# A change to a kernel

A Trainium2 kernel in raw Bass. Each change is traced through the code before it is run; then its result is given, and at the end why.

## The inputs

From the reference program:

~~~python
D_MODEL = 1024
BATCH = 1
SEQ = 256
DEPTH = 1
CHUNK = 64
ROPE_THETA = 10000.0
NORM_EPS = 1e-6
MLA_HEADS = 8
MLA_Q_LORA = 384
MLA_KV_LORA = 256
MLA_NOPE = 128
MLA_ROPE = 64
MLA_V = 128
MLA_QK = MLA_NOPE + MLA_ROPE
MLA_Q_BLOCK = 128
DSA_HEADS = 8
DSA_HEAD_DIM = 128
IDX_HEADS = 8
IDX_HEAD_DIM = 64
IDX_ROPE = 32
DSA_TOPK_MAX = 256
DSA_Q_BLOCK = 16
N_BRANCHES = 2
IN_SPLIT_SIZES = (
    MLA_Q_LORA,
    MLA_KV_LORA,
    MLA_ROPE,
    3 * DSA_HEADS * DSA_HEAD_DIM,
    IDX_HEADS * IDX_HEAD_DIM,
    IDX_HEAD_DIM,
    IDX_HEADS,
    N_BRANCHES * D_MODEL,
)
D_IN = (MLA_Q_LORA + MLA_KV_LORA + MLA_ROPE + 3 * DSA_HEADS * DSA_HEAD_DIM
        + IDX_HEADS * IDX_HEAD_DIM + IDX_HEAD_DIM + IDX_HEADS + N_BRANCHES * D_MODEL)
N_EXPERTS = 32
MOE_TOP_K = 4
D_EXPERT = 1024
SWIGLU_LIMIT = 7.0
SWIGLU_ALPHA = 1.702
MOE_BLOCK = 128
kernel_name = "hybrid_mla_dsa_gated_moe_block"
_drawn_inputs = setup_inputs
def setup_inputs(seed: int = 0) -> dict:
    key = jax.random.key(seed)
    ks = jax.random.split(key, 20)
    def w(k, shape, fan_in):
        return jax.random.normal(k, shape, jnp.float32) * (fan_in ** -0.5)
    def gain(k, shape):
        return 1.0 + 0.05 * jax.random.normal(k, shape, jnp.float32)
    def bias(k, shape, scale=0.01):
        return scale * jax.random.normal(k, shape, jnp.float32)
    L = DEPTH
    return {
        "x": jax.random.normal(ks[0], (BATCH, SEQ, D_MODEL), jnp.float32),
        "norm_attn_g": gain(ks[1], (L, D_MODEL)),
        "w_in": w(ks[2], (L, D_MODEL, D_IN), D_MODEL),
        "q_lora_g": gain(ks[3], (L, MLA_Q_LORA)),
        "kv_lora_g": gain(ks[4], (L, MLA_KV_LORA)),
        "w_uq": w(ks[5], (L, MLA_Q_LORA, MLA_HEADS * MLA_QK), MLA_Q_LORA),
        "w_uk": w(ks[6], (L, MLA_KV_LORA, MLA_HEADS * MLA_NOPE), MLA_KV_LORA),
        "w_uv": w(ks[7], (L, MLA_KV_LORA, MLA_HEADS * MLA_V), MLA_KV_LORA),
        "w_o_mla": w(ks[8], (L, MLA_HEADS * MLA_V, D_MODEL), MLA_HEADS * MLA_V),
        "w_o_dsa": w(ks[9], (L, DSA_HEADS * DSA_HEAD_DIM, D_MODEL), DSA_HEADS * DSA_HEAD_DIM),
        "b_gate": bias(ks[10], (L, N_BRANCHES * D_MODEL), 0.1),
        "w_out": w(ks[11], (L, D_MODEL, D_MODEL), D_MODEL),
        "norm_ffn_g": gain(ks[12], (L, D_MODEL)),
        "w_router": w(ks[13], (L, D_MODEL, N_EXPERTS), D_MODEL),
        "b_router": bias(ks[14], (L, N_EXPERTS)),
        "w_gate_up": w(ks[15], (L, N_EXPERTS, D_MODEL, 2 * D_EXPERT), D_MODEL),
        "b_gate_up": bias(ks[16], (L, N_EXPERTS, 2 * D_EXPERT)),
        "w_down": w(ks[17], (L, N_EXPERTS, D_EXPERT, D_MODEL), D_EXPERT),
        "b_down": bias(ks[18], (L, N_EXPERTS, D_MODEL)),
        "norm_final_g": gain(ks[19], (D_MODEL,)),
    }
def setup_inputs(seed=0):
    import zlib
    import numpy as np
    out = dict(_drawn_inputs(seed))
    spreads = {}
    factors = {'q_lora_g': 2.893, 'b_gate_up': 8.0, 'b_down': 8.0}
    for name, (base, spread) in spreads.items():
        noise = np.random.default_rng([zlib.crc32(name.encode()), seed]).standard_normal(out[name].shape)
        drawn = base * np.exp(spread * noise) if base else spread * noise
        out[name] = __import__('jax').numpy.asarray(drawn.astype(out[name].dtype))
    for name, factor in factors.items():
        out[name] = (out[name] * factor).astype(out[name].dtype)
    return out
~~~

## The kernel

This version passes the check below. Parts that the changes do not touch are left out, as marked.

~~~python
import concourse.bass as bass
from concourse import mybir
from contextlib import ExitStack
D_MODEL = 1024
SEQ = 256
CHUNK = 64
NORM_EPS = 1e-6
ROPE_THETA = 10000.0
HEADS = 8
HD = 128
Q_LORA = 384
KV_LORA = 256
MLA_ROPE = 64
MLA_QK = HD + MLA_ROPE
IDX_HEADS = 8
IDX_DIM = 64
IDX_ROPE = 32
TOP_K = SEQ // 4
N_EXPERTS = 32
MOE_TOP_K = 4
D_EXPERT = 1024
SWIGLU_LIMIT = 7.0
SWIGLU_ALPHA = 1.702
P = 128
T = SEQ // P
KD = D_MODEL // P
COLS = 512
W_LAT = Q_LORA + KV_LORA + MLA_ROPE
W_IDX = IDX_HEADS * IDX_DIM + IDX_DIM + IDX_HEADS
C_QKV = W_LAT
C_IDX = C_QKV + 3 * HEADS * HD
C_GATE = C_IDX + W_IDX
D_IN = C_GATE + 2 * D_MODEL
LATC = W_LAT // 2
IDXC = W_IDX // 2
SLOTS = 64
ASSIGNED = SEQ * MOE_TOP_K
MAX_EXTRA = (ASSIGNED - 1) // SLOTS
EXTRA_COLS = 16
assert MAX_EXTRA < EXTRA_COLS
MASKED = -(2.0 ** 100)
TAKEN = -(2.0 ** 127)
RING = 6
RINGW = 4096
CONST = {}
_at = 0
for _name, _w in (("ident", P), ("cos_d", T * HD), ("sin_d", T * HD), ("cos_m", T * MLA_ROPE),
                  ("sin_m", T * MLA_ROPE), ("cos_i", T * IDX_ROPE), ("sin_i", T * IDX_ROPE),
                  ("chunk_mask", 3 * P), ("before", P), ("ones", P), ("slot_no", SLOTS),
                  ("extra_base", EXTRA_COLS), ("extra_no", EXTRA_COLS), ("row_of", 4 * SLOTS)):
    CONST[_name] = (_at, _w)
    _at += _w
CONST_W = _at
def hybrid_block_kernel(nc, x, norm_attn_g, w_in, q_lora_g, kv_lora_g, w_uq, w_uk, w_uv, w_o_mla, w_o_dsa,
                        b_gate, w_out, norm_ffn_g, w_router, b_router, w_gate_up, b_gate_up, w_down,
                        b_down, norm_final_g, consts, out):
    fp32 = mybir.dt.float32
    i32 = mybir.dt.int32
    ALU = mybir.AluOpType
    ACT = mybir.ActivationFunctionType
    AX = mybir.AxisListType.X
    x_v = x.rearrange("b (t p) d -> p (b t) d", p=P)
    out_v = out.rearrange("b (t p) d -> p (b t) d", p=P)
    w_in_v = w_in.rearrange("a (k p) n -> p (a k) n", p=P)
    uq_v = w_uq.rearrange("a (k p) (h c) -> p (a k) h c", p=P, c=MLA_QK)
    uk_v = w_uk.rearrange("a (k p) n -> p (a k) n", p=P)
    uv_v = w_uv.rearrange("a (k p) n -> p (a k) n", p=P)
    oa_v = w_o_mla.rearrange("a (k p) n -> p (a k) n", p=P)
    ob_v = w_o_dsa.rearrange("a (k p) n -> p (a k) n", p=P)
    wo_v = w_out.rearrange("a (k p) n -> p (a k) n", p=P)
    wr_v = w_router.rearrange("a (k p) n -> p (a k) n", p=P)
    gu_v = w_gate_up.rearrange("a e (h p k) n -> (a e) h p k n", h=2, k=4)
    dn_v = w_down.rearrange("a e (h p k) n -> (a e) h p k n", h=2, k=4)
    bgu_v = b_gate_up.rearrange("a e (n c) -> (a e) n c", c=COLS)
    bdn_v = b_down.rearrange("a e n -> (a e) n")
    READER = {"lat0": "lat01", "lat1": "lat11", "idx0": "idx01", "idx1": "idx11", "uqn": "qn3", "uqr": "qr1",
              "ukv": "vm11"}
    READER.update({f"qkv{c}": (f"qk{c}1" if c < 4 else f"v{c - 4}1") for c in range(6)})
    READER.update({f"gate{c}": f"gate{c}1" for c in range(4)})
    READER.update({f"{u}{c}": f"{n}{c}1" for u, n in (("oa", "ya"), ("ob", "yb"), ("wo", "xo")) for c in range(2)})
    UNITS = list(READER)
    DMAS = {"uqn": 3, "uqr": 3, "ukv": 2}
    NU = len(UNITS)
    loaded = [0] * RING
    UNIT = {}
    for n, name in enumerate(UNITS):
        s = n % RING
        loaded[s] += 16 * DMAS.get(name, 1)
        UNIT[name] = (s, loaded[s], UNITS[n - RING] if n >= RING else None)
    LOADS, PLACES, PERIOD = 6, 9, 3
    GU_LOADS = 4
    freed = [(NU + j) % RING for j in range(RING)]
    SPARE_A, SPARE_B, SPARE_C = RING, RING + 1, RING + 2
    ORDER = freed[0:3] + [SPARE_A, SPARE_B] + freed[3:] + [SPARE_C]
    LAST_FRONT = {s: READER[UNITS[NU - RING + j]] for j, s in enumerate(freed)}
    tiles = [f"hT{t}{q}" for t in range(T) for q in range(2)]
    tiles += [f"lat{c}{t}" for c in range(2) for t in range(T)]
    tiles += [f"idx{c}{t}" for c in range(2) for t in range(T)]
    tiles += [f"{n}{t}" for t in range(T) for n in ("cqT", "ckvT")]
    tiles += [f"qn{g}" for g in range(4)] + [f"qr{t}" for t in range(T)] + [f"kn{g}" for g in range(4)]
    tiles += [f"vm{c}{t}" for c in range(2) for t in range(T)]
    tiles += [f"qiT{t}" for t in range(T)] + ["kiT"] + [f"qrT{t}" for t in range(T)]
    tiles += [f"raw{t}{g}" for t in range(T) for g in range(4)]
    QK = [(c, t) for c in range(4) for t in range(T)]
    for n in range(len(QK) + 1):
        if n < len(QK):
            tiles.append("qk%d%d" % QK[n])
        if n:
            tiles.append("qkT%d%d" % QK[n - 1])
    NH = 2 * HEADS
    BETWEEN = {1 + 2 * n: ("v", n // T, n % T) for n in range(2 * T)}
    BETWEEN.update({HEADS + 3 + n: ("gate", n // T, n % T) for n in range(4 * T)})
    for s in range(NH + 3):
        tiles += [f"s{s}"] * (s < NH) + [f"pT{s - 2}"] * (2 <= s < NH + 2) + [f"o{s - 3}"] * (s >= 3)
        if s in BETWEEN:
            tiles.append("%s%d%d" % BETWEEN[s])
    tiles += [f"{n}{c}{t}" for n in ("ya", "yb") for c in range(2) for t in range(T)]
    tiles += ["mT00", "mT01", "xo00", "mT10", "mT11", "xo10", "xo01", "nT00", "nT01", "xo11"]
    tiles += ["logits", "nT10", "nT11", "rank", "count", "gT"]
    NBANK = 8
    ROUTING = {"logits": 7, "nT10": 4, "nT11": 5, "rank": 5, "count": 4, "gT": 6}
    TILE, USES = {}, [0] * NBANK
    for n, name in enumerate(tiles):
        b = ROUTING.get(name, n % NBANK)
        TILE[name] = (b, USES[b])
        USES[b] += 1
    with ExitStack() as ctx:
        def sb(name, cols, parts=P, dt=fp32):
            return ctx.enter_context(nc.sbuf_tensor(name, [parts, cols], dt))
        def sem(name):
            return ctx.enter_context(nc.semaphore(name))
        ring = [sb(f"ring{s}", RINGW) for s in range(RING)]
        cst = sb("cst", CONST_W)
        resid = sb("resid", T * D_MODEL)
        hT_m = sb("hT_m", KD * SEQ)
        mem_q = sb("mem_q", 2048)
        mem_k = sb("mem_k", 2048)
        mem_v = sb("mem_v", 2048)
        mem_qn = sb("mem_qn", 2048)
        mem_qr = sb("mem_qr", 1024)
        mem_kv = sb("mem_kv", 4096)
        mem_lt = sb("mem_lt", 1280)
        roped = sb("roped", 3 * COLS)
        rot_a = sb("rot_a", COLS)
        rot_b = sb("rot_b", COLS)
        att = sb("att", 7 * 3 * P)
        kr_pad = sb("kr_pad", T * 3 * MLA_ROPE)
        ki_pad = sb("ki_pad", T * 3 * IDX_DIM)
        krT = sb("krT", 2 * SEQ)
        score = sb("score", 3 * P)
        sel_mask = sb("sel_mask", 3 * P)
        top8 = sb("top8", 8)
        wi = sb("wi", T * IDX_HEADS)
        ssq, msq, root, rstd = [sb(n, 5 * T) for n in ("ssq", "msq", "root", "rstd")]
        N_ATT, N_LAT, N_FFN, N_OUT = 0, T, 3 * T, 4 * T
        negmax = sb("negmax", T * NH)
        psums = sb("psums", T * NH)
        rsum = sb("rsum", T * NH)
        table_i = sb("table_i", 2 * EXTRA_COLS, 1, i32)
        def const(name, t=None):
            a, w = CONST[name]
            if t is None:
                return cst[:, a:a + w]
            w //= T
            return cst[:, a + t * w:a + (t + 1) * w]
        ident = const("ident")
        X = resid[:, :].rearrange("p (t d) -> p t d", t=T)
        HT = hT_m[:, :].rearrange("p (k n) -> p k n", k=KD)
        H = mem_q[:, :].rearrange("p (t d) -> p t d", t=T)
        QI = mem_q[:, 0:1024].rearrange("p (g n) -> p g n", g=4)
        QT = mem_q[:, :].rearrange("p (h n) -> p h n", h=HEADS)
        IDX = mem_k[:, 0:T * W_IDX].rearrange("p (t d) -> p t d", t=T)
        KI = mem_k[:, 1280:1280 + 2 * SEQ].rearrange("p (e n) -> p e n", e=2)
        KT = mem_k[:, :].rearrange("p (h n) -> p h n", h=HEADS)
        gain_ffn = mem_k[:, 0:D_MODEL]
        gain_out = mem_lt[:, 0:D_MODEL]
        LAT = mem_v[:, 0:T * W_LAT].rearrange("p (t d) -> p t d", t=T)
        VD = mem_v[:, :].rearrange("p (t d) -> p t d", t=T)
        MG = VD
        HN = VD
        QN = mem_qn[:, :].rearrange("p (h n) -> p h n", h=HEADS)
        lora_gain = mem_qr[:, 0:Q_LORA + KV_LORA]
        QR = mem_qr[:, :].rearrange("p (g n) -> p g n", g=4)
        gain_attn = mem_kv[:, 0:D_MODEL]
        KN = mem_kv[:, 0:2048].rearrange("p (h n) -> p h n", h=HEADS)
        VM = mem_kv[:, 2048:4096].rearrange("p (t d) -> p t d", t=T)
        G = mem_kv[:, :].rearrange("p (t d) -> p t d", t=T)
        gate_bias = [mem_qr[:, 0:COLS], mem_qr[:, COLS:2 * COLS], mem_lt[:, 0:COLS], mem_lt[:, COLS:2 * COLS]]
        LT = mem_lt[:, :].rearrange("p (k n) -> p k n", k=5)
        KR = krT[:, :].rearrange("p (e n) -> p e n", e=2)
        S = [att[:, 3 * P * b:3 * P * (b + 1)] for b in range(2)]
        PR = [att[:, 3 * P * (2 + b):3 * P * (3 + b)] for b in range(3)]
        PT = [att[:, 3 * P * (5 + b):3 * P * (6 + b)] for b in range(2)]
        RELU = [att[:, COLS * b:COLS * (b + 1)] for b in range(2)]
# ... lines 195 to 197 left out
        XG = att[:, 512:1024]
        XGT = att[:, 1024:1536].rearrange("p (k s) -> p k s", k=4)
        GC = att[:, 1536:2048]
        AC = att[:, 2048:2560]
        junk = att[:, 1536:2560]
        SG = roped[:, 0:512]
        Y_0 = roped[:, 0:512]
        ACT_T = roped[:, 512:1024].rearrange("p (k s) -> p k s", k=4)
        BIAS = [roped[:, 1024:1536], rot_a[:, :], att[:, 0:512]]
        Y = rot_b[:, :]
        PGT = mem_qr[:, 0:512].rearrange("p (h n) -> p h n", h=2)
        GP = mem_qr[:, 512:640].rearrange("p (t s) -> p t s", t=T)
        PG = mem_qr[:, 640:1024].rearrange("p (t s) -> p t s", t=T)
# ... lines 211 to 213 left out
        def by_te(ap):
            return ap.rearrange("p (t e) -> p t e", t=T)
        TE = T * N_EXPERTS
        LGE, CH, GT_, R1, DX, IX, U2, VG = [krT[:, n * TE:(n + 1) * TE] for n in range(8)]
        _r = [0]
        def small(cols):
            _r[0] += cols
            return score[:, _r[0] - cols:_r[0]]
        LPAD, LREP = [small(T * (N_EXPERTS + MOE_TOP_K)) for _ in range(2)]
        REP = small(T * 8)
        nmx, gs, grs, W1, GW = [small(T) for _ in range(5)]
        NB, EXTRA_END, EXTRA_AT = [small(N_EXPERTS) for _ in range(3)]
        assert _r[0] <= 3 * P
        ET = GC
        ER = sel_mask[:, 0:EXTRA_COLS + 1]
# ... lines 229 to 232 left out
        bank = [ctx.enter_context(nc.psum_tensor(f"bank{b}", [P, COLS], fp32)) for b in range(NBANK)]
        BG, BL, BY, BM = bank[4], bank[5], bank[6], bank[7]
        def ps(name):
            return bank[TILE[name][0]]
# ... lines 237 to 291 left out
        pgT_ps = sem("pgT_ps")
        pgT_sb = sem("pgT_sb")
        acc_done = sem("acc_done")
        place_loaded = unit_loaded + [sem(f"spare_loaded{j}") for j in range(PLACES - RING)]
# ... lines 296 to 300 left out
        def wait_full(eng, name):
            b, n = TILE[name]
            eng.wait_ge(psum_full[b], n + 1)
        def wait_sb(eng, name):
            b, n = TILE[name]
            eng.wait_ge(psum_emptied[b], n + 1)
        def emptied(name):
            return psum_emptied[TILE[name][0]]
        def full(name):
            return psum_full[TILE[name][0]]
        def loads_landed(m, r, j):
            n = LOADS * r + j
            s = ORDER[n % PLACES]
            each = 16 if whole[s] is not None else 32
            before = loaded[s] if s < RING else 0
            return s, before + each * (n // PLACES + 1) + each * 2 * m
        def over_extra(eng, prepare, item, n_extra):
            with eng.If(n_extra > 0):
                prepare()
                with eng.Fori(0, MAX_EXTRA) as q:
                    with eng.If(q < n_extra):
                        item(q)
        def over_extra_by_period(eng, prepare, item, n_extra):
            m0, r0 = divmod(N_EXPERTS, PERIOD)
            with eng.If(n_extra > 0):
                prepare()
                with eng.Fori(0, MAX_EXTRA // PERIOD) as g:
                    for k in range(PERIOD):
                        dm, r = divmod(r0 + k, PERIOD)
                        with eng.If(g * PERIOD + k < n_extra):
                            item(g + (m0 + dm), r, g * PERIOD + k)
        def load_n_extra(eng):
            eng.wait_ge(table, 1)
            return eng.value_load(table_i[0:1, EXTRA_COLS:EXTRA_COLS + 1], min_val=0, max_val=MAX_EXTRA)
        def row(v):
            return v.rearrange("a n -> (a n)").partition_broadcast(P)
        def tok(t):
            return slice(t * P, (t + 1) * P)
        @block.sync
        def _(sp):
            def load(name, parts):
                slot, _, before = UNIT[name]
                if before:
                    wait_full(sp, READER[before])
                for dst, src in parts(ring[slot]):
                    sp.dma_start(dst, src).then_inc(unit_loaded[slot], 16)
            def cols(view, a, n, k):
                return lambda r: [(r[:, 0:k * n].rearrange("p (k n) -> p k n", k=k), view[:, :, a:a + n])]
            for t in range(T):
                sp.dma_start(X[:, t, :], x_v[:, t, :]).then_inc(x_in[t], 16)
            for c in range(2):
                load(f"lat{c}", cols(w_in_v, c * LATC, LATC, KD))
            for c in range(2):
                load(f"idx{c}", cols(w_in_v, C_IDX + c * IDXC, IDXC, KD))
# ... lines 355 to 367 left out
            def item_load(r, j, e):
# ... lines 369 to 373 left out
                src = src.rearrange("e p k n -> p (e k) n")
                if whole[s] is not None:
                    sp.dma_start(whole[s].rearrange("p (k n) -> p k n", k=k), src).then_inc(place_loaded[s], 16)
                else:
# ... lines 378 to 380 left out
            def bias_load(r, e):
                sp.dma_start(BIAS[r][0:4, :], bgu_v[e, :, :].rearrange("e n c -> (e n) c")).then_inc(bias_in[r], 16)
            for n in range(PLACES):
                if ORDER[n] < RING:
                    wait_full(sp, LAST_FRONT[ORDER[n]])
                elif ORDER[n] == SPARE_C:
                    wait_full(sp, "logits")
                    sp.wait_ge(hf_ready, 2 * T)
                else:
# ... lines 390 to 395 left out
            def item(i, r, e, first=0):
                for j in range(first, LOADS):
                    if j == 3:
                        if isinstance(i, int) and i < PERIOD:
                            sp.wait_ge(zeroed, i + 3)
                        else:
# ... lines 402 to 419 left out
            def extra(m, r, q):
                e = sp.value_load(table_i[0:1, bass.ds(q, 1)], min_val=0, max_val=N_EXPERTS - 1)
                item(q + N_EXPERTS, r, bass.ds(e, 1))
# ... lines 423 to 428 left out
        def _(pool):
            nc.gpsimd.memset(kr_pad[:, :], 0.0).then_inc(pads_zero, 1)
            nc.gpsimd.memset(ki_pad[:, :], 0.0).then_inc(pads_zero, 1)
            wait_sb(pool, f"yb1{T - 1}")
            nc.gpsimd.memset(BIAS[0], 0.0).then_inc(zeroed, 1)
            nc.gpsimd.memset(PG[:, :, :], 0.0).then_inc(zeroed, 1)
            nc.gpsimd.memset(Y_0, 0.0).then_inc(zeroed, 1)
            pool.wait_ge(zeroed, 3)
            for h in range(2):
                pool.dma_start(Y_0[SLOTS * h:SLOTS * h + N_EXPERTS, :], bdn_v[:, h * COLS:(h + 1) * COLS])\
                    .then_inc(b_down_in, 16)
            pool.wait_ge(merged, 2 * T)
            nc.gpsimd.memset(BIAS[1], 0.0).then_inc(zeroed, 1)
            wait_sb(pool, "logits")
            nc.gpsimd.memset(BIAS[2], 0.0).then_inc(zeroed, 1)
            pool.wait_ge(b_down_in, 32)
        @block.scalar
        def _(act):
# ... lines 447 to 452 left out
            def square(dst, src, junk):
                if n_squares[0]:
                    act.wait_ge(squares, n_squares[0])
                nc.scalar.activation(junk, src, ACT.Square, accum_out=dst).then_inc(squares, 1)
                n_squares[0] += 1
            def roots_of(n, a, b):
                act.wait_ge(means, n)
                nc.scalar.activation(root[:, a:b], msq[:, a:b], ACT.Sqrt).then_inc(roots, 1)
            def evacuate(name, dst, src, scale=None):
                wait_full(act, name)
                if scale is None:
                    ins = nc.scalar.activation(dst, src, ACT.Copy)
                else:
                    ins = nc.scalar.activation(dst, src, ACT.Identity, scale=scale)
                ins.then_inc(emptied(name), 1)
            def blocks(name, k=4):
                return ps(name)[:, 0:k * P].rearrange("p (k n) -> p k n", k=k)
# ... lines 470 to 472 left out
            for t in range(T):
                for q in range(2):
                    evacuate(f"hT{t}{q}", HT[:, 4 * q:4 * q + 4, tok(t)], blocks(f"hT{t}{q}"))
            roots_of(1, N_ATT, N_ATT + T)
            act.wait_ge(rstd_ready, 1)
            def att_scale(t):
                return rstd[:, N_ATT + t:N_ATT + t + 1]
            for c in range(2):
                for t in range(T):
                    evacuate(f"lat{c}{t}", LAT[:, t, c * LATC:(c + 1) * LATC], ps(f"lat{c}{t}")[:, 0:LATC], att_scale(t))
            wait_sb(act, f"lat1{T - 1}")
            for t in range(T):
# ... lines 485 to 515 left out
                    wait_full(act, n)
                    nc.scalar.activation(RELU[u % 2][:, 0:2 * keys], ps(n)[:, 0:2 * keys], ACT.Relu,
                                         scale=IDX_DIM ** -0.5).then_inc(emptied(n), 1)
            for c, t in QK:
                evacuate(f"qkT{c}{t}", (QT, KT)[c // 2][:, 4 * (c % 2):4 * (c % 2) + 4, tok(t)], blocks(f"qkT{c}{t}"))
            for s in range(NH + 2):
                if s < NH:
                    act.wait_ge(masked, s + 1)
                    for t in range(T):
                        a, w, col = t * P, P * (t + 1), s * T + t
                        nc.scalar.activation(PR[s % 3][:, a:a + w], S[s % 2][:, a:a + w], ACT.Exp,
                                             bias=negmax[:, col:col + 1],
                                             accum_out=psums[:, col:col + 1]).then_inc(exped, 1)
                if s >= 2:
                    evacuate(f"pT{s - 2}", PT[s % 2], ps(f"pT{s - 2}")[:, 0:3 * P])
                if s in BETWEEN and BETWEEN[s][0] == "v":
                    _, c, t = BETWEEN[s]
                    evacuate(f"v{c}{t}", VD[:, t, c * COLS:(c + 1) * COLS], ps(f"v{c}{t}")[:, :], att_scale(t))
                if s == HEADS + 2:
                    for c in range(4):
                        act.dma_start(gate_bias[c], b_gate[0, c * COLS:(c + 1) * COLS].partition_broadcast(P))\
                            .then_inc(gate_bias_in, 16)
            act.dma_start(gain_ffn, row(norm_ffn_g)).then_inc(gain_in, 16)
            act.dma_start(w_rt, wr_v).then_inc(router_in, 16)
            act.dma_start(b_rt, row(b_router)).then_inc(router_in, 16)
            for c in range(4):
                for t in range(T):
                    wait_sb(act, f"gate{c}{t}")
                    g = G[:, t, c * COLS:(c + 1) * COLS]
                    nc.scalar.activation(g, g, ACT.Sigmoid).then_inc(gate_sig, 1)
            act.dma_start(gain_out, norm_final_g.partition_broadcast(P)).then_inc(out_gain_in, 16)
            for t in range(T):
                for q in range(2):
                    evacuate(f"mT{t}{q}", HT[:, 4 * q:4 * q + 4, tok(t)], blocks(f"mT{t}{q}"))
            for t in range(T):
                for c in range(2):
                    wait_sb(act, f"xo{c}{t}")
                square(ssq[:, N_FFN + t:N_FFN + t + 1], X[:, t, :], junk)
                for q in range(2):
                    evacuate(f"nT{t}{q}", HT[:, 4 * q:4 * q + 4, tok(t)], blocks(f"nT{t}{q}"))
            roots_of(3, N_FFN, N_FFN + T)
            act.wait_ge(rstd_ready, 3)
            for t in range(T):
                nc.scalar.activation(HN[:, t, :], HN[:, t, :], ACT.Identity,
                                     scale=rstd[:, N_FFN + t:N_FFN + t + 1]).then_inc(hn_ready, 1)
            act.wait_ge(b_down_in, 32)
            nc.scalar.activation(Y, Y_0, ACT.Copy).then_inc(y_sb, 1)
            act.wait_ge(logits_in, 1)
            for t in range(T):
                nc.scalar.activation(LGE3[:, t, :], LG3[:, t, :], ACT.Exp, bias=nmx[:, t:t + 1]).then_inc(router_exp, 1)
            def gathered(item):
                act.wait_ge(xg_ps, item + 1)
                nc.scalar.activation(XG, BM[:, :], ACT.Copy).then_inc(xg_sb, 1)
                act.wait_ge(xgT_ps, item + 1)
                nc.scalar.activation(XGT, BY[:, :].rearrange("p (k s) -> p k s", k=4), ACT.Copy).then_inc(xgT_sb, 1)
            gathered(0)
            def item(i, last=False):
                act.wait_ge(clipped, i + 1)
                nc.scalar.activation(SG, GC, ACT.Sigmoid, scale=SWIGLU_ALPHA).then_inc(sig, 1)
                if not last:
                    gathered(i + 1)
                act.wait_ge(actT_ps, i + 1)
                nc.scalar.activation(ACT_T, BM[:, :].rearrange("p (k s) -> p k s", k=4), ACT.Copy).then_inc(actT_sb, 1)
                act.wait_ge(y_ps, i + 1)
                nc.scalar.activation(Y, BY[:, :], ACT.Copy).then_inc(y_sb, 1)
            with act.Fori(0, N_EXPERTS - 1) as i:
                item(i)
            item(N_EXPERTS - 1, last=True)
            over_extra(act, lambda: gathered(N_EXPERTS), lambda q: item(q + N_EXPERTS), load_n_extra(act))
            nc.scalar.activation(root[:, N_ATT:N_ATT + 1], const("ones")[:, 0:1], ACT.Sqrt)
            for t in range(T):
                act.wait_ge(resid_done, 2 * t + 2)
                square(ssq[:, N_OUT + t:N_OUT + t + 1], X[:, t, :], junk)
            for t in range(T):
                roots_of(4 + t, N_OUT + t, N_OUT + t + 1)
        @block.tensor
        def _(pe):
            def claim(name):
                b, n = TILE[name]
                if n:
                    pe.wait_ge(psum_emptied[b], n)
                return bank[b]
            def arrived(name):
                pe.wait_ge(unit_loaded[UNIT[name][0]], UNIT[name][1])
                return ring[UNIT[name][0]]
            def transposes(name, sources):
                o = claim(name)
                for n, src in enumerate(sources):
                    last = nc.tensor.transpose(o[:, n * P:(n + 1) * P], src, ident)
                last.then_inc(full(name), 1)
            def product(o, lhs, rhs, kk):
                for k in range(kk):
                    last = nc.tensor.matmul(o, lhs(k), rhs(k), start=(k == 0), stop=(k == kk - 1))
                return last
            def chunk(unit, name, a, width=COLS):
                w = arrived(unit)[:, 0:KD * width].rearrange("p (k n) -> p k n", k=KD)
                for t in range(T):
                    o = claim(f"{name}{t}")
                    product(o[:, 0:width], lambda k: a[:, k, tok(t)], lambda k: w[:, k, :], KD)\
                        .then_inc(full(f"{name}{t}"), 1)
            def one(name, unit, c, t, a, width=COLS):
                w = arrived(unit)[:, 0:KD * width].rearrange("p (k n) -> p k n", k=KD)
                o = claim(f"{name}{c}{t}")
                product(o[:, 0:width], lambda k: a[:, k, tok(t)], lambda k: w[:, k, :], KD)\
                    .then_inc(full(f"{name}{c}{t}"), 1)
            def turned(name, a, t):
                for q in range(2):
                    transposes(f"{name}{t}{q}", [a[:, t, (4 * q + b) * P:(4 * q + b + 1) * P] for b in range(4)])
            def turned_in(name, t):
                for q in range(2):
                    wait_sb(pe, f"{name}{t}{q}")
            pe.wait_ge(ident_in, 16)
            for t in range(T):
                pe.wait_ge(h_ready, t + 1)
                turned("hT", H, t)
            for t in range(T):
                turned_in("hT", t)
            for c in range(2):
                chunk(f"lat{c}", f"lat{c}", HT, LATC)
            for c in range(2):
                chunk(f"idx{c}", f"idx{c}", HT, IDXC)
            pe.wait_ge(lat_ready, 2 * T)
            pe.wait_ge(kr_roped, T)
            for t in range(T):
                transposes(f"cqT{t}", [LAT[:, t, k * P:(k + 1) * P] for k in range(3)])
                transposes(f"ckvT{t}", [LAT[:, t, Q_LORA + k * P:Q_LORA + (k + 1) * P] for k in range(2)]
                           + [kr_pad3[:, t, MLA_ROPE:3 * MLA_ROPE], kr_pad3[:, t, 0:2 * MLA_ROPE]])
            for t in range(T):
                wait_sb(pe, f"cqT{t}")
                wait_sb(pe, f"ckvT{t}")
            w = arrived("uqn")[:, 0:3 * 1024].rearrange("p (k n) -> p k n", k=3)
            for g in range(4):
                o = claim(f"qn{g}")
                for h in range(2):
                    last = product(o[:, h * SEQ:(h + 1) * SEQ], lambda k: w[:, k, (2 * g + h) * HD:(2 * g + h + 1) * HD],
                                   lambda k: LT[:, k, :], 3)
                last.then_inc(full(f"qn{g}"), 1)
            wr = arrived("uqr")[:, 0:3 * 512].rearrange("p (k n) -> p k n", k=3)
            for t in range(T):
                o = claim(f"qr{t}")
                product(o[:, :], lambda k: LT[:, k, tok(t)], lambda k: wr[:, k, :], 3).then_inc(full(f"qr{t}"), 1)
            wkv = arrived("ukv")[:, :].rearrange("p (v k n) -> p v k n", v=2, k=2)
            for g in range(4):
                o = claim(f"kn{g}")
                for h in range(2):
                    last = product(o[:, h * SEQ:(h + 1) * SEQ],
                                   lambda k: wkv[:, 0, k, (2 * g + h) * HD:(2 * g + h + 1) * HD],
                                   lambda k: LT[:, 3 + k, :], 2)
                last.then_inc(full(f"kn{g}"), 1)
            for c in range(2):
                for t in range(T):
                    o = claim(f"vm{c}{t}")
                    product(o[:, :], lambda k: LT[:, 3 + k, tok(t)], lambda k: wkv[:, 1, k, c * COLS:(c + 1) * COLS], 2)\
                        .then_inc(full(f"vm{c}{t}"), 1)
            for t in range(T):
                pe.wait_ge(idx_roped, t + 1)
                transposes(f"qiT{t}", [roped[:, t * COLS + g * P:t * COLS + (g + 1) * P] for g in range(4)])
            transposes("kiT", [ki_pad3[:, t, a:a + P] for t in range(T) for a in (IDX_DIM, 0)])
            for t in range(T):
                pe.wait_ge(tok_roped, t + 1)
                transposes(f"qrT{t}", [q_rot[t][:, g * P:(g + 1) * P] for g in range(4)])
            wait_sb(pe, "kiT")
            for t in range(T):
                keys = P * (t + 1)
                for g in range(4):
                    o = claim(f"raw{t}{g}")
                    for e in range(2):
                        last = nc.tensor.matmul(o[:, e * keys:(e + 1) * keys], QI[:, g, tok(t)], KI[:, e, 0:keys],
                                                start=True, stop=True)
                    last.then_inc(full(f"raw{t}{g}"), 1)
            for n in range(len(QK) + 1):
                if n < len(QK):
                    c, t = QK[n]
                    w = arrived(f"qkv{c}")[:, :].rearrange("p (k n) -> p k n", k=KD)
                    o = claim(f"qk{c}{t}")
                    product(o[:, :], lambda k: HT[:, k, tok(t)], lambda k: w[:, k, :], KD).then_inc(full(f"qk{c}{t}"), 1)
                if n:
                    pe.wait_ge(tok_roped, T + n)
                    a = COLS * ((n + 1) % 3)
                    transposes("qkT%d%d" % QK[n - 1], [roped[:, a + g * P:a + (g + 1) * P] for g in range(4)])
            wait_sb(pe, "qkT%d%d" % QK[-1])
            for s in range(NH + 3):
                if s < NH:
                    h = s % HEADS
                    o = claim(f"s{s}")
                    for t in range(T):
                        w = P * (t + 1)
                        ot = o[:, t * P:t * P + w]
                        if s < HEADS:
                            nc.tensor.matmul(ot, QN[:, h, tok(t)], KN[:, h, 0:w], start=True, stop=False)
                            last = nc.tensor.matmul(ot, QR[:, h // 2, tok(t)], KR[:, h % 2, 0:w], start=False, stop=True)
                        else:
                            last = nc.tensor.matmul(ot, QT[:, h, tok(t)], KT[:, h, 0:w], start=True, stop=True)
                    last.then_inc(full(f"s{s}"), 1)
                if 2 <= s < NH + 2:
                    pe.wait_ge(normed, s - 1)
                    transposes(f"pT{s - 2}", [PR[(s - 2) % 3][:, a * P:(a + 1) * P] for a in range(3)])
                if s >= 3:
                    h = (s - 3) % HEADS
                    v = (VM if s - 3 < HEADS else VD)
                    if s - 3 == HEADS:
                        wait_sb(pe, "v11")
                    pt = PT[(s - 3) % 2]
                    o = claim(f"o{s - 3}")
                    wait_sb(pe, f"pT{s - 3}")
                    nc.tensor.matmul(o[:, 0:SEQ], v[:, 0, h * HD:(h + 1) * HD], pt[:, 0:SEQ], start=True, stop=False)
                    nc.tensor.matmul(o[:, P:SEQ], v[:, 1, h * HD:(h + 1) * HD], pt[:, SEQ:3 * P],
                                     start=False, stop=True).then_inc(full(f"o{s - 3}"), 1)
                if s in BETWEEN:
                    kind, c, t = BETWEEN[s]
                    one(kind, f"qkv{4 + c}" if kind == "v" else f"gate{c}", c, t, HT)
            for h in range(NH):
                wait_sb(pe, f"o{h}")
            for name, unit, a in (("ya", "oa", QN), ("yb", "ob", QT)):
                for c in range(2):
                    for t in range(T):
                        one(name, f"{unit}{c}", c, t, a)
            pe.wait_ge(merged, T + 1)
            turned("mT", MG, 0)
            for t in range(T):
                turned_in("mT", t)
                for c in range(2):
                    if (t, c) == (0, 1):
                        pe.wait_ge(merged, 2 * T)
                        turned("mT", MG, 1)
                    elif (t, c) == (1, 1):
                        pe.wait_ge(hf_ready, 2)
                        turned("nT", HN, 0)
                    one("xo", f"wo{c}", c, t, HT)
            turned_in("nT", 0)
            pe.wait_ge(router_in, 32)
            o = claim("logits")
            for t in range(T):
                for k in range(KD):
                    if (t, k) == (0, 4):
                        pe.wait_ge(hf_ready, 2 * T)
                        turned("nT", HN, 1)
                    elif (t, k) == (1, 0):
                        turned_in("nT", 1)
                    last = nc.tensor.matmul(o[:, t * N_EXPERTS:(t + 1) * N_EXPERTS], HT[:, k, tok(t)], w_rt[:, k, :],
                                            start=(k == 0), stop=(k == KD - 1))
            last.then_inc(full("logits"), 1)
            pe.wait_ge(chosen, 1)
            o = claim("rank")
            for t in range(T):
                ot = o[:, t * N_EXPERTS:(t + 1) * N_EXPERTS]
                for b in range(t + 1):
                    last = nc.tensor.matmul(ot, const("ones") if b < t else const("before"), CH3[:, b, :],
                                            start=(b == 0), stop=(b == t))
            last.then_inc(full("rank"), 1)
            o = claim("count")
            product(o[:, 0:N_EXPERTS], lambda b: const("ones"), lambda b: CH3[:, b, :], T).then_inc(full("count"), 1)
            def gates_turned(o):
                for h in range(2):
                    for t in range(T):
                        a = SLOTS * (1 - h)
                        last = nc.tensor.transpose(o[:, (T * h + t) * P:(T * h + t + 1) * P], PG[:, t, a:a + P], ident)
                return last
            def gather(item):
                pe.wait_ge(p_ready, item + 1)
                for t in range(T):
                    for h in range(2):
                        last = nc.tensor.matmul(BM[SLOTS * h:SLOTS * (h + 1), :], GP[:, t, :],
                                                HN[:, t, h * COLS:(h + 1) * COLS], start=(t == 0), stop=(t == T - 1))
                last.then_inc(xg_ps, 1)
            def turn_rows(item):
                pe.wait_ge(xg_sb, item + 1)
                pe.wait_ge(pgT_sb, item + 1)
                rows = XG.rearrange("p (c k) -> p k c", k=4)
                for k in range(4):
                    last = nc.tensor.transpose(BY[:, k * P:(k + 1) * P], rows[:, k, :], ident)
                last.then_inc(xgT_ps, 1)
            def scatter(start=False, stop=False):
                for t in range(T):
                    for h in range(2):
                        ins = nc.tensor.matmul(bank[2 * t + h][:, :], PGT[:, h, tok(t)], Y, start=start, stop=stop)
                        if stop:
                            ins.then_inc(acc_done, 1)
            wait_sb(pe, "logits")
            pe.wait_ge(hn_ready, T)
            gather(0)
            pe.wait_ge(gates_in, 1)
            gates_turned(claim("gT")).then_inc(full("gT"), 1)
            turn_rows(0)
            for b in range(6):
                pe.wait_ge(psum_emptied[b], USES[b])
            def scatter_last(i):
                pe.wait_ge(y_sb, i + 1)
                pe.wait_ge(pgT_sb, i + 1)
                scatter(start=isinstance(i, int) and i == 0)
                pe.wait_ge(pg_ready, i + 1)
                gates_turned(BY).then_inc(pgT_ps, 1)
            def item(m, r, last=False):
                i = m * PERIOD + r
                def landed(j):
                    s, value = loads_landed(m, r, j)
                    pe.wait_ge(place_loaded[s], value)
                    return place[s]
                pe.wait_ge(xgT_sb, i + 1)
                for j in range(GU_LOADS):
                    if j == GU_LOADS - 1:
                        pe.wait_ge(bias_in[r], m * 16 + 16)
                        for n in range(4):
                            ins = nc.tensor.matmul((BG, BL)[n // 2][SLOTS * (n % 2):SLOTS * (n % 2 + 1), :],
                                                   const("row_of")[:, n * SLOTS:(n + 1) * SLOTS], BIAS[r],
                                                   start=False, stop=False)
                        ins.then_inc(bias_used, 1)
                    w = landed(j)
                    for k in range(2):
                        lhs = XGT[:, 2 * (j % 2) + k, SLOTS * (j // 2):SLOTS * (j // 2 + 1)]
                        for n in range(4):
                            ins = nc.tensor.matmul((BG, BL)[n // 2][SLOTS * (n % 2):SLOTS * (n % 2 + 1), :], lhs,
                                                   w[k][:, n * COLS:(n + 1) * COLS], start=(j == 0 and k == 0),
                                                   stop=(j == GU_LOADS - 1 and k == 1))
                    ins.then_inc(load_used[j] if j < GU_LOADS - 1 else h_done, 1)
                scatter_last(i)
                if not last:
                    gather(i + 1)
                    turn_rows(i + 1)
                pe.wait_ge(act_ready, i + 1)
                rows = AC.rearrange("p (c k) -> p k c", k=4)
                for k in range(4):
                    ins = nc.tensor.transpose(BM[:, k * P:(k + 1) * P], rows[:, k, :], ident)
                ins.then_inc(actT_ps, 1)
                pe.wait_ge(actT_sb, i + 1)
                if last:
                    pe.wait_ge(pgT_sb, i + 2)
                else:
                    pe.wait_ge(xgT_sb, i + 2)
                for h in range(2):
                    w = landed(GU_LOADS + h)
                    for k in range(4):
                        for n in range(2):
                            ins = nc.tensor.matmul(BY[SLOTS * n:SLOTS * (n + 1), :],
                                                    ACT_T[:, k, SLOTS * h:SLOTS * (h + 1)],
                                                    w[k // 2][:, (k % 2) * D_MODEL + n * COLS:(k % 2) * D_MODEL + (n + 1) * COLS],
                                                    start=(h == 0 and k == 0), stop=(h == 1 and k == 3))
                    ins.then_inc(load_used[GU_LOADS] if h == 0 else y_ps, 1)
            for r in range(PERIOD):
                item(0, r)
            with pe.Fori(1, N_EXPERTS // PERIOD) as m:
                for r in range(PERIOD):
                    item(m, r)
            for i in range(N_EXPERTS - N_EXPERTS % PERIOD, N_EXPERTS):
                item(i // PERIOD, i % PERIOD, last=(i == N_EXPERTS - 1))
            n_extra = load_n_extra(pe)
            def prepare():
                gather(N_EXPERTS)
                pe.wait_ge(y_sb, N_EXPERTS + 1)
                turn_rows(N_EXPERTS)
            over_extra_by_period(pe, prepare, lambda m, r, q: item(m, r), n_extra)
            pe.wait_ge(y_sb, n_extra + (N_EXPERTS + 1))
            pe.wait_ge(pgT_sb, n_extra + (N_EXPERTS + 1))
            scatter(stop=True)
        @block.vector
        def _(dve):
            steps = [0]
            def step(ins):
                steps[0] += 1
                ins.then_inc(dve_step, 1)
                dve.wait_ge(dve_step, steps[0])
            def norm_scale(n, n_squares, *parts):
                dve.wait_ge(squares, n_squares)
                for a, b, width in parts:
                    last = nc.vector.tensor_scalar(msq[:, a:b], ssq[:, a:b], 1.0 / width, NORM_EPS, ALU.mult, ALU.add)
                last.then_inc(means, 1)
                dve.wait_ge(roots, n)
                a, b = parts[0][0], parts[-1][1]
                nc.vector.reciprocal(rstd[:, a:b], root[:, a:b]).then_inc(rstd_ready, 1)
                dve.wait_ge(rstd_ready, n)
# ... lines 886 to 906 left out
            def freed_at(name):
                return (emptied(name), TILE[name][1] + 1)
# ... lines 909 to 946 left out
            for t in range(T):
                keys = P * (t + 1)
                sc = score[:, t * P:t * P + keys]
                for g in range(4):
                    u = 4 * t + g
                    wait_sb(dve, f"raw{t}{g}")
                    for e in range(2):
                        r = RELU[u % 2][:, e * keys:(e + 1) * keys]
                        w = wi[:, t * IDX_HEADS + 2 * g + e:t * IDX_HEADS + 2 * g + e + 1]
                        if g == 0 and e == 0:
                            ins = nc.vector.tensor_scalar(sc, r, w, None, ALU.mult)
                        else:
# ... lines 959 to 965 left out
            def select(t):
                sc = score[:, t * P:t * P + P * (t + 1)]
                for _ in range(TOP_K // 8):
                    step(nc.vector.max(top8[:, :], sc))
                    step(nc.vector.match_replace(sc, top8[:, :], sc, TAKEN))
                step(nc.vector.tensor_scalar(sel_mask[:, t * P:t * P + P * (t + 1)], sc, TAKEN, MASKED,
                                             ALU.not_equal, ALU.mult))
# ... lines 973 to 984 left out
            for s in range(NH + 3):
# ... lines 986 to 1005 left out
                if s >= 3:
                    n = f"o{s - 3}"
                    wait_full(dve, n)
                    nc.vector.tensor_copy((QN if s - 3 < HEADS else QT)[:, (s - 3) % HEADS, :], ps(n)[:, 0:SEQ])\
                        .then_inc(emptied(n), 1)
                if s in BETWEEN and BETWEEN[s][0] == "gate":
                    _, c, t = BETWEEN[s]
                    n = f"gate{c}{t}"
# ... lines 1014 to 1048 left out
            nc.vector.memset(LPAD3[:, :, N_EXPERTS:], TAKEN)
            wait_full(dve, "logits")
            for t in range(T):
                ins = nc.vector.scalar_tensor_tensor(LG3[:, t, :], ps("logits")[:, t * N_EXPERTS:(t + 1) * N_EXPERTS],
                                                     rstd[:, N_FFN + t:N_FFN + t + 1], b_rt, ALU.mult, ALU.add)
            ins.then_inc(emptied("logits"), 1)
            dve.wait_ge(*freed_at("logits"))
            for t in range(T):
                ins = nc.vector.max(REP3[:, t, :], LG3[:, t, :])
# ... lines 1058 to 1064 left out
            dve.wait_ge(chosen, 1)
            wait_full(dve, "rank")
            nc.vector.scalar_tensor_tensor(R1, ps("rank")[:, 0:TE], 1.0, CH, ALU.add, ALU.mult)\
                .then_inc(emptied("rank"), 1)
            dve.wait_ge(*freed_at("rank"))
            def te(ap, t, e):
                return ap[:, bass.ds(e + t * N_EXPERTS, 1)]
            def one_hot(item, done):
                for t in range(T):
                    ins = nc.vector.tensor_scalar(GP[:, t, :], const("slot_no"), te(R1, t, item), None, ALU.is_equal)
                ins.then_inc(done, 1)
# ... lines 1076 to 1085 left out
            def gated(item, done):
                for t in range(T):
                    ins = nc.vector.tensor_scalar(PG[:, t, SLOTS:2 * SLOTS], const("slot_no"), te(R1, t, item),
                                                  te(GT_, t, item), ALU.is_equal, ALU.mult)
                ins.then_inc(done, 1)
            wait_full(dve, "count")
            cnt = ps("count")[:, 0:N_EXPERTS]
            step(nc.vector.tensor_scalar(NB, cnt, SLOTS + 0.5, None, ALU.is_gt))
            step(nc.vector.scalar_tensor_tensor(NB, cnt, 2 * SLOTS + 0.5, NB, ALU.is_gt, ALU.add))
            nc.vector.scalar_tensor_tensor(NB, cnt, 3 * SLOTS + 0.5, NB, ALU.is_gt, ALU.add).then_inc(emptied("count"), 1)
            dve.wait_ge(*freed_at("count"))
            wait_full(dve, "gT")
            nc.vector.tensor_copy(PGT, ps("gT")[:, :].rearrange("p (h n) -> p h n", h=2)).then_inc(pgT_sb, 1)
            gated(0, pg_ready)
            step(nc.vector.tensor_tensor_scan(EXTRA_END, const("ones")[:, 0:N_EXPERTS], NB, 0.0, ALU.mult, ALU.add))
# ... lines 1101 to 1112 left out
            EXTRA_STEPS = 4
            def extra_route(q):
                at = [0]
                def do(ins):
                    at[0] += 1
                    ins.then_inc(extra_step, 1)
                    dve.wait_ge(extra_step, q * EXTRA_STEPS + at[0])
# ... lines 1120 to 1126 left out
            def extra_one_hot():
                for t in range(T):
                    ins = nc.vector.tensor_scalar(GP[:, t, :], const("slot_no"), W1[:, t:t + 1], None, ALU.is_equal)
                ins.then_inc(p_ready, 1)
            def extra_gated():
                for t in range(T):
                    ins = nc.vector.tensor_scalar(PG[:, t, SLOTS:2 * SLOTS], const("slot_no"), W1[:, t:t + 1],
                                                  GW[:, t:t + 1], ALU.is_equal, ALU.mult)
                ins.then_inc(pg_ready, 1)
            def gates_in_sbuf(i):
                dve.wait_ge(pgT_ps, i + 1)
                nc.vector.tensor_copy(PGT, BY[:, :].rearrange("p (h n) -> p h n", h=2)).then_inc(pgT_sb, 1)
            def swiglu(i):
                dve.wait_ge(h_done, i + 1)
                nc.vector.tensor_scalar(GC, BG[:, :], SWIGLU_LIMIT, None, ALU.min).then_inc(clipped, 1)
                nc.vector.tensor_scalar(AC, BL[:, :], SWIGLU_LIMIT, -SWIGLU_LIMIT, ALU.min, ALU.max)
                dve.wait_ge(sig, i + 1)
                nc.vector.tensor_tensor(GC, GC, SG, ALU.mult).then_inc(glu_done, 1)
                dve.wait_ge(glu_done, i + 1)
                nc.vector.scalar_tensor_tensor(AC, AC, 1.0, GC, ALU.add, ALU.mult).then_inc(act_ready, 1)
# ... lines 1147 to 1154 left out
            def prepare():
                extra_route(0)
                dve.wait_ge(xg_ps, N_EXPERTS)
                extra_one_hot()
                extra_gated()
            def extra(q):
                i = q + N_EXPERTS
                extra_route(q + 1)
                dve.wait_ge(xg_ps, i + 1)
                extra_one_hot()
                swiglu(i)
                gates_in_sbuf(i)
                extra_gated()
# ... lines 1168 to 1178 left out
def constants(np):
    c = {"ident": np.eye(P), "ones": np.ones((P, P))}
    pos = np.arange(SEQ, dtype=np.float32).reshape(T, P, 1)
    def tables(rot, key):
        half = rot // 2
        freq = np.float32(ROPE_THETA) ** (-np.arange(half, dtype=np.float32) / np.float32(half))
        ang = (pos * freq.astype(np.float32)).astype(np.float32)
        cos, sin = np.cos(ang), np.sin(ang)
        c["cos_" + key] = np.concatenate([cos, cos], -1).transpose(1, 0, 2).reshape(P, -1)
        c["sin_" + key] = np.concatenate([-sin, sin], -1).transpose(1, 0, 2).reshape(P, -1)
# ... lines 1189 to 1195 left out
    c["slot_no"] = np.tile(np.arange(1, SLOTS + 1), (P, 1))
    c["extra_base"] = np.tile(np.arange(EXTRA_COLS) * SLOTS, (P, 1))
    c["extra_no"] = np.tile(np.arange(EXTRA_COLS), (P, 1))
    c["row_of"] = (q == np.arange(4 * SLOTS)[None] // SLOTS) * 1.0
    return np.ascontiguousarray(np.concatenate([c[n] for n in CONST], 1).astype(np.float32))
_INS = ['x', 'norm_attn_g', 'w_in', 'q_lora_g', 'kv_lora_g', 'w_uq', 'w_uk', 'w_uv', 'w_o_mla', 'w_o_dsa',
        'b_gate', 'w_out', 'norm_ffn_g', 'w_router', 'b_router', 'w_gate_up', 'b_gate_up', 'w_down',
        'b_down', 'norm_final_g']
def kernel(**inputs):
# ... lines 1205 to 1210 left out
    for name in _INS:
        a = _np.ascontiguousarray(inputs[name])
        arrays[f"in_{name}"] = a
        args.append(nc.dram_tensor(f"in_{name}", a.shape, _mybir.dt.from_np(a.dtype), kind="ExternalInput").ap())
    a = constants(_np)
    arrays["in_consts"] = a
    args.append(nc.dram_tensor("in_consts", a.shape, _mybir.dt.from_np(a.dtype), kind="ExternalInput").ap())
    o = nc.dram_tensor("out_0", (1, SEQ, D_MODEL), _mybir.dt.float32, kind="ExternalOutput").ap()
# ... lines 1219 to 1221 left out
~~~

## The check

Each version is built for the chip and then run in the instruction-level simulator with its race detector on. The run must end, and the outputs must be finite and agree with the reference within bounds. A version can fail by a data race, a semaphore race, a deadlock, NaN or inf, wrong values, a read of memory that it has not written, or a refusal by the build. The simulator fills memory that was never written with NaN and refuses most reads of bytes that still belong to an earlier tile.

## Change 1, to the kernel above

~~~diff
--- before.py
+++ after.py
@@ -118,7 +118,7 @@
     tiles += ["mT00", "mT01", "xo00", "mT10", "mT11", "xo10", "xo01", "nT00", "nT01", "xo11"]
     tiles += ["logits", "nT10", "nT11", "rank", "count", "gT"]
     NBANK = 8
-    ROUTING = {"logits": 7, "nT10": 4, "nT11": 5, "rank": 5, "count": 4, "gT": 6}
+    ROUTING = {"logits": 7, "nT10": 4, "nT11": 5, "rank": 5, "count": 4, "gT": 5}
     TILE, USES = {}, [0] * NBANK
     for n, name in enumerate(tiles):
         b = ROUTING.get(name, n % NBANK)
@@ -586,7 +586,6 @@
             for t in range(T):
                 act.wait_ge(resid_done, 2 * t + 2)
                 square(ssq[:, N_OUT + t:N_OUT + t + 1], X[:, t, :], junk)
-            for t in range(T):
                 roots_of(4 + t, N_OUT + t, N_OUT + t + 1)
         @block.tensor
         def _(pe):
@@ -628,10 +627,11 @@
             for t in range(T):
                 pe.wait_ge(h_ready, t + 1)
                 turned("hT", H, t)
-            for t in range(T):
-                turned_in("hT", t)
             for c in range(2):
-                chunk(f"lat{c}", f"lat{c}", HT, LATC)
+                for t in range(T):
+                    if c == 0:
+                        turned_in("hT", t)
+                    one("lat", f"lat{c}", c, t, HT, LATC)
             for c in range(2):
                 chunk(f"idx{c}", f"idx{c}", HT, IDXC)
             pe.wait_ge(lat_ready, 2 * T)
@@ -780,7 +780,8 @@
                 last.then_inc(xg_ps, 1)
             def turn_rows(item):
                 pe.wait_ge(xg_sb, item + 1)
-                pe.wait_ge(pgT_sb, item + 1)
+                if not (isinstance(item, int) and item == 0):
+                    pe.wait_ge(pgT_sb, item + 1)
                 rows = XG.rearrange("p (c k) -> p k c", k=4)
                 for k in range(4):
                     last = nc.tensor.transpose(BY[:, k * P:(k + 1) * P], rows[:, k, :], ident)
~~~

### Trace

1. The diff, hunk by hunk.
   - `ROUTING`: `gT` moves from bank 6 to bank 5. This alters `TILE["gT"]`, `USES[5]` and `USES[6]`, and everything reached through `ps("gT")`, `full("gT")` and `claim("gT")`.
   - Scalar tail: the second `for t in range(T):` goes, so `roots_of(4 + t, ...)` now follows each `square`. Semaphores: `squares`, `means`, `roots`, `resid_done`.
   - Tensor front: the `hT` waits and the two `lat` chunks become one loop of `one("lat", f"lat{c}", c, t, HT, LATC)`, with `turned_in("hT", t)` inside the c == 0 pass.
   - `turn_rows`: the wait on `pgT_sb` is skipped for the Python integer item 0. It touches bank 6 (`BY`).

2. The tile numbering is needed for the first hunk.
   - Front tiles: hT 4, lat 4, idx 4, cqT/ckvT 4, qn 4, qr 2, kn 4, vm 4, qiT/kiT/qrT 5, raw 8 make 43. The 16 of qk and qkT make 59.
   - The attention loop adds 48 for s, pT and o, plus 12 from `BETWEEN`: 119. ya and yb add 8: 127.
   - So `mT00` is 127, `xo00` 129, `xo10` 132, `xo01` 133, `nT00` 134, `nT01` 135, `xo11` 136, and `logits` 137 to `gT` 142 are routed by name.
   - Bank 5 takes numbers 5, 13, ..., 133, which is 17 tiles, then `nT11` (n = 17), `rank` (n = 18) and now `gT` (n = 19). `USES[5]` is 20; it was 19.
   - Bank 6 takes 6, ..., 134, which is 17 tiles, the last being `nT00`. `USES[6]` is 17; it was 18.

3. Is `gT` written over live data in bank 5? `claim("gT")` reads `if n: pe.wait_ge(psum_emptied[b], n)`, so it waits for 19 on bank 5. The nineteenth increment is the vector read of `rank`, `.then_inc(emptied("rank"), 1)` on the instruction that makes `R1`. That instruction waits only for `rank` to be full and for `chosen`. The transposes therefore start after the reader of `rank` completes. The output is 4 × 128 fp32 columns, exactly one 2 KiB bank. This is safe, and `full("gT")` follows the tile to bank 5.

4. Who frees `gT`, and who waits for that? After `turn_rows(0)` the tensor queue runs `for b in range(6): pe.wait_ge(psum_emptied[b], USES[b])`. At b = 5 this now asks for 20.
   - The vector reader is `nc.vector.tensor_copy(PGT, ps("gT")[:, :]...).then_inc(pgT_sb, 1)`. It increments `pgT_sb` and not `emptied("gT")`.
   - In the old layout that was harmless: bank 6 lies outside `range(6)`, and reuse of bank 6 was guarded by `pgT_sb` in `turn_rows`.
   - In the new layout `psum_emptied[5]` gets one increment for each of the 17 numbered tiles, one for `nT11` (scalar `evacuate`) and one for `rank`: 19.

5. Could some other increment supply the twentieth? The later loop bodies use their own semaphores: `swiglu` reads `BL` (bank 5) and increments `act_ready`, `clipped` and `glu_done`, while `gates_in_sbuf` increments `pgT_sb`. The scalar item increments `xg_sb`, `xgT_sb`, `sig`, `actT_sb` and `y_sb`. None touches `psum_emptied`. They also lie behind the blocked queue: `swiglu(0)` waits for `h_done`, which only the tensor engine's `item(0, 0)` increments, and that comes after the loop over banks. Lines 1101 to 1112 follow the `gT` copy and are left out; nothing printed shows a bank release there. By the printed lines the value stays at 19.

6. What do the other queues do then? Vector passes `gT`, runs `gated(0, pg_ready)` and stops at `h_done`. Scalar finishes `gathered(0)` and stops at `clipped`, which vector would raise only after `h_done`. Sync goes on until its places need `load_used` or its like, also tensor increments. No queue can move tensor past the wait for 20, so this is a hang on every schedule.

7. `turn_rows(0)` without `pgT_sb`: does `BY` still hold something? `BY` is bank 6, whose last earlier tile is `nT00`. Tensor ran `turned_in("nT", 0)` before `logits`, which waits for 17 releases of bank 6, the scalar copy of `nT00`. No later tile uses bank 6 now that `gT` has left. `XG` itself is covered by `xg_sb >= 1`, kept in the line above. `PGT` is not read by `turn_rows`; its first reader, `scatter_last(0)`, keeps `pe.wait_ge(pgT_sb, i + 1)`. Calls with items 1 and up, loop values included, keep the wait. This removal matches the new bank.

8. Had bank 5 been reached, `BL` (bank 5) would be overwritten by `item(0, 0)` with `start=True`, and the wait at step 4 is the line meant to keep that after the read of `gT`. The hang precedes any such conflict.

9. The `lat` loop. For c = 0, t = 0 tensor waits for `hT00` and `hT01`, then reads `HT[:, k, tok(0)]`, columns 0 to 127 of each block. Scalar may still be writing `tok(1)`, columns 128 to 255, which are other bytes. For t = 1 `turned_in("hT", 1)` comes first. For c = 1 both halves are already awaited. `one` builds `lat00`, `lat01`, `lat10`, `lat11`, the names in `tiles`, in the same order, on banks 4 to 7 with n = 0. `arrived("lat0")` is repeated, an already met wait. The reader `lat01` still closes the slot of `lat0`. No fault.

10. The scalar tail. Order becomes square(0), `roots_of(4)`, square(1), `roots_of(5)`. `roots_of(4)` waits for `means >= 4`, raised in `norm_scale` after `squares` reaches the count it is given. If that count for n = 4 included the second square, a cycle would arise; the calls lie in the left-out lines 1168 to 1178, so this stays open. It comes after the expert loop in any case, which tensor never enters.

11. Weighing. The `lat` loop and the trimmed `turn_rows` close on `turned_in` and on the release of `nT00`. The tail order is undecided and later. The move of `gT` into a bank covered by `range(6)`, with no release on its reader, leaves tensor waiting for 20 where only 19 arrive. It comes first and does not depend on timing. The forecast is a deadlock.

Verdict before the run: it deadlocks (chance of passing: 4 in 100).

### Result

The version deadlocked.

~~~text
DeadlockException: Deadlock detected!
simulate(): machine quiescent with 11 timeline(s) still parked — deadlock:
  The program has branches, so an instruction said to be still to come may never run.
  Core 0: PE is stuck at I-1910 (EventSemaphore, just before kernel.py:828): psum_emptied5 (Sem125) is 19 and must be >= 20. Everything found on this core that adds to it has run; DVE I-3604 (TensorScalarPtr, kernel.py:1068) is the last in program order.
  Core 0: DVE is stuck at I-3672 (TensorScalarPtr, kernel.py:1142): h_done (Sem174) is 0 and must be >= 1. PE I-1950 (Matmult, kernel.py:828) would add 1, but comes 36 instructions after I-1910, where PE is stuck; 10 more instructions would add to it.
  Core 0: SP is stuck at I-125 (DMACopy, kernel.py:376): load_used0 (Sem106) is 0 and must be >= 1. PE I-1918 (Matmult, kernel.py:828) would add 1, but comes 8 instructions after I-1910, where PE is stuck; 10 more instructions would add to it.
  Core 0: PL is stuck at I-3822 (Ev
~~~

## Trying a fix

Steps 4 and 5 found it: the message's psum_emptied5 at 19, with 20 required, is `USES[5]` counting `gT`, whose reader increments only `pgT_sb`. The repair keeps the 19 releases and waits for `pgT_sb` before bank 5 is reused.

~~~diff
--- before.py
+++ after.py
@@ -800,5 +800,6 @@
             turn_rows(0)
             for b in range(6):
-                pe.wait_ge(psum_emptied[b], USES[b])
+                pe.wait_ge(psum_emptied[b], USES[b] - (b == TILE["gT"][0]))
+            pe.wait_ge(pgT_sb, 1)
             def scatter_last(i):
                 pe.wait_ge(y_sb, i + 1)
~~~

Tensor asks bank 5 for 19, which the `rank` reader supplies, and `pgT_sb >= 1` orders the copy of `gT` before `item(0, 0)` overwrites `BL`. The next `pgT_sb` increment needs `pgT_ps`, a later tensor increment, so the wait is ordered. The remaining risk is the scalar tail: a left-out vector call that counts both squares before `means` reaches 4 would close a cycle. A count per token is likelier, so a pass is expected. Chance of passing: 84 in 100.

The patched version passed the check.

The run bears out the count of 19 for bank 5 and, though no run tested the wait on `pgT_sb` or the other hunks alone, shows no fault under the check in the tail, the `lat` loop or `turn_rows`; the patched version was not run on a chip. The forecast's count per token guessed at left-out lines. The patch cures the fault: tensor no longer waits for a release that never comes, the wait on `pgT_sb` keeps the copy of `gT` before `item(0, 0)`, and nothing of the change is given up. Bank 5's wait for 19 was already met at `claim("gT")`.

## Why change 1 failed

The deciding rule comes from the code: a wait on a count needs that many increments, and `USES` counts tiles whether or not their readers release them through `psum_emptied`.

Before the change `gT` sat in bank 6, outside `range(6)`, and the wait on `pgT_sb` in `turn_rows` guarded that bank's reuse.

A chip would hang too, since the Trainium skill's "Debugging Trainium Hangs" names unsatisfiable semaphore waits as a cause; not run there.

The trace in hindsight. The forecast was right. Steps 2 and 4 decided it, with the count for bank 5 and the release missing from the copy into `PGT`.

Step 5 rested partly on left-out lines, for a release after the `gT` copy; the message closes this, naming the DVE instruction at line 1068, which reads `rank`, as the last adder in program order. Step 6's stops of DVE and SP agree with the message.

Step 10 left the tail order open, because the `norm_scale` calls are not printed. The patched version keeps that tail, the `lat` loop and the trimmed `turn_rows`, and it passes, so none of them is a fault under the check.

To carry over. When a PSUM tile moves to another bank, recount every wait that uses that bank's total and check that the tile's reader increments that bank's release semaphore, or else leave the tile out of the awaited count and wait for the semaphore that its reader does increment. A total that counts a tile whose reader signals only through another semaphore is one more than the releases that arrive.
